# A change to a kernel

A Trainium2 kernel in Tile. Each change is traced through the code before it is run; then its result is given, and at the end why.

## The inputs

From the reference program:

~~~python
D_MODEL = 1024
BATCH = 1
SEQ = 128
DEPTH = 2
DEC_BATCH = 1
DEC_SEQ = 512
PAST_LEN = 128
GRID_W = 64
HEAD_DIM = 64
N_HEADS_A = 16
N_KV_A = 4
WINDOW = 128
BLOCK = 128
N_HEADS_B = 16
WIN_R = 8
WIN_C = 16
D_FF = 2816
CONV_W = 3
ROPE_BASE = 10000.0
EPS = 1e-6
SCALE = HEAD_DIM ** -0.5
N_A = (DEPTH + 1) // 2
N_B = DEPTH // 2
kernel_name = 'hybrid_prefix_diffusion_step'
_drawn_inputs = setup_inputs
def setup_inputs(seed: int = 0) -> dict:
    key = jax.random.key(seed)
    ks = jax.random.split(key, 26)
    f32 = jnp.float32
    def nrm(k, shape, scale):
        return jax.random.normal(k, shape, f32) * scale
    qkv_a = (N_HEADS_A + 2 * N_KV_A) * HEAD_DIM
    qkv_b = 3 * N_HEADS_B * HEAD_DIM
    return {
        'x_prompt': nrm(ks[0], (BATCH, SEQ, D_MODEL), 1.0),
        'x_sample': nrm(ks[1], (DEC_BATCH, DEC_SEQ, D_MODEL), 1.0),
        'cache_k_a': nrm(ks[2], (DEC_BATCH, N_A, PAST_LEN, N_KV_A, HEAD_DIM), 1.0),
        'cache_v_a': nrm(ks[3], (DEC_BATCH, N_A, PAST_LEN, N_KV_A, HEAD_DIM), 1.0),
        'cache_k_b': nrm(ks[4], (DEC_BATCH, N_B, PAST_LEN, N_HEADS_B, HEAD_DIM), 1.0),
        'cache_v_b': nrm(ks[5], (DEC_BATCH, N_B, PAST_LEN, N_HEADS_B, HEAD_DIM), 1.0),
        'c': nrm(ks[6], (DEC_BATCH, D_MODEL), 1.0),
        'c_ctx': nrm(ks[7], (D_MODEL,), 1.0),
        'norm_attn_w': 1.0 + nrm(ks[8], (DEPTH, D_MODEL), 0.05),
        'norm_ffn_w': 1.0 + nrm(ks[9], (DEPTH, D_MODEL), 0.05),
        'w_ada': nrm(ks[10], (DEPTH, D_MODEL, 6 * D_MODEL), D_MODEL ** -0.5),
        'b_ada': nrm(ks[11], (DEPTH, 6 * D_MODEL), 0.02),
        'w_qkv_a': nrm(ks[12], (N_A, D_MODEL, qkv_a), D_MODEL ** -0.5),
        'q_norm_a': 1.0 + nrm(ks[13], (N_A, HEAD_DIM), 0.05),
        'k_norm_a': 1.0 + nrm(ks[14], (N_A, HEAD_DIM), 0.05),
        'sink_a': nrm(ks[15], (N_A, N_HEADS_A), 0.5),
        'w_o_a': nrm(ks[16], (N_A, N_HEADS_A * HEAD_DIM, D_MODEL), (N_HEADS_A * HEAD_DIM) ** -0.5),
        'w_qkv_b': nrm(ks[17], (N_B, D_MODEL, qkv_b), D_MODEL ** -0.5),
        'q_norm_b': 1.0 + nrm(ks[18], (N_B, HEAD_DIM), 0.05),
        'k_norm_b': 1.0 + nrm(ks[19], (N_B, HEAD_DIM), 0.05),
        'rpb_b': nrm(ks[20], (N_B, N_HEADS_B, 2 * WIN_R - 1, 2 * WIN_C - 1), 0.5),
        'w_o_b': nrm(ks[21], (N_B, N_HEADS_B * HEAD_DIM, D_MODEL), (N_HEADS_B * HEAD_DIM) ** -0.5),
        'w_up': nrm(ks[22], (DEPTH, D_MODEL, 2 * D_FF), D_MODEL ** -0.5),
        'conv_w': nrm(ks[23], (DEPTH, CONV_W, 2 * D_FF), 0.5),
        'conv_b': nrm(ks[24], (DEPTH, 2 * D_FF), 0.02),
        'w_down': nrm(ks[25], (DEPTH, D_FF, D_MODEL), D_FF ** -0.5),
    }
def setup_inputs(seed=0):
    import zlib
    import numpy as np
    out = dict(_drawn_inputs(seed))
    spreads = {}
    factors = {'q_norm_a': 8.0, 'sink_a': 64.0, 'q_norm_b': 8.0, 'conv_b': 4.026}
    for name, (base, spread) in spreads.items():
        noise = np.random.default_rng([zlib.crc32(name.encode()), seed]).standard_normal(out[name].shape)
        drawn = base * np.exp(spread * noise) if base else spread * noise
        out[name] = __import__('jax').numpy.asarray(drawn.astype(out[name].dtype))
    for name, factor in factors.items():
        out[name] = (out[name] * factor).astype(out[name].dtype)
    return out
~~~

## The kernel

This version passes the check below. Parts that the changes do not touch are left out, as marked.

~~~python
from contextlib import ExitStack
from itertools import chain
import numpy as np
import concourse.bass as bass
import concourse.tile as tile
from concourse import bass_utils, mybir
from concourse.masks import make_identity
F32 = mybir.dt.float32
F32R = mybir.dt.float32r
AF = mybir.ActivationFunctionType
OP = mybir.AluOpType
AX = mybir.AxisListType
PSUM = bass.MemoryType.PSUM
DRAM = bass.MemoryType.DRAM
P = 128
D = 1024
NS = 512
T = 640
NT = 5
HD = 64
NF = 22
EPS = 1e-6
NEG = -1.0e30
TU = 47
PAT = {"A0": "QQQQQQQQATT", "A1": "QQAQAQQAQQTQT", "A2": "QQAQAQQAQQTQT", "A3": "QSQQQASQQSTQSQATA", "AT": "VSOVSOVSOVSOVOVO" "TVSOVSOTVSOVSOVOVO" "VSOVSOVSOVSOVO" "OOOVOV",
       "a0": "QSSQQVVVSASVQVQTVQQQTQ", "a1": "SSQVVQQAVSVQSQQVQTVQQT", "a2": "SSQQVVAQSVQQSVVQTQVQQT",
       "a3": "QVSSQQQAVSVVSVQVQQQTQT", "a4": "SSQQVVQSSQVAVQVVQTQQTQ",
       "b0": "QSVPQSQHPQVVQQQQ", "b1": "QSQPHPSQQVVQHQQHV", "b2": "QSHPQVSQHPVQHQQVQ",
       "b3": "HHQSVVHSQVQQPQHQPQ", "b4": "SHPQQQVSPQVQHVQQH", "BT": "SPOSPOVSPOVSPOVSPOVSPOV" "HPOHPOHOHOHOHOHOOO" "SOHVSOPHVSPOHVSPOHVSPOHHH" "SPOVSPOVSPOVSPOVSPO" "POOVOVOVOV"}
def _f(ap):
    return ap.bitcast(F32)
class Trunk:
    def __init__(self, nc, tc, I, O, ctx):
        self.nc, self.tc, self.I, self.O = nc, tc, I, O
        self.top = ctx
        self.act_pin = None
        self.chain = self.dma_chain = False
    def pool(self, ctx, name, bufs=1, space=None, side=None):
        kw = dict(name=name, bufs=bufs)
        if space is not None:
            kw["space"] = space
        if space is not DRAM:
            kw["reuse_waits"] = "tile"
        if side is not None:
            kw["side"] = side
        return ctx.enter_context(self.tc.tile_pool(**kw))
    def setup(self):
        nc, I = self.nc, self.I
        cp = self.cp = self.pool(self.top, "const")
        self.sm = self.pool(self.top, "small", bufs=4)
        self.ap = self.pool(self.top, "act", bufs=8)
        self.dp = self.pool(self.top, "dram", space=DRAM)
        craw = cp.tile([P, 8, 2], F32, name="craw")
        nc.sync.dma_start(craw, I["c2"])
        self.cT = cp.tile([P, 8, 2], F32, name="cT")
        silu = nc.scalar.activation(self.cT, craw, AF.Silu)
        self.pin_exp(silu)
        self.ident = cp.tile([P, P], F32, name="ident")
        make_identity(nc, self.ident)
        self.identr = cp.tile([P, P], F32R, name="identr")
        nc.vector.tensor_copy(self.identr, self.ident)
        self.normw = cp.tile([P, 2, 2, 8], F32, name="normw")
        nc.sync.dma_start(self.normw, I["normw"])
        self.bcol = cp.tile([P, 2, 48], F32, name="bcol")
        nc.sync.dma_start(self.bcol, I["bcol"])
        self.mcol = [cp.tile([P, 2, 48], F32, name=f"mcol{l}") for l in range(2)]
        self.abA = {}
        self.gd = self.dp.tile([2, 2, 2, D], F32, name="gd")
        e = cp.tile([P, 4], F32, name="e01f")
# ... lines 70 to 72 left out
        self.e01 = cp.tile([P, 2, 2], F32R, name="e01")
        nc.vector.tensor_copy(self.e01.rearrange("p a b -> p (a b)"), e)
    def pin_exp(self, after):
        ld = self.nc.scalar.preload_act_table_set("natural_log_exp_and_others")
        self.dep(ld, after)
        self.act_pin = ld
    def dep(self, ins, on):
        self.tc.add_manual_dep(
            ins.ins, on.ins.name,
            mybir.DependencyInfo(mybir.DependencyClass.NoSync, mybir.DependencyReason.DATA),
            reason="order")
    def dma(self, out, in_):
        i = self.nc.sync.dma_start(out, in_)
        if self.dma_chain:
            self.tc.keep_in_program_order(i)
        return i
    def mm(self, out, lhsT, rhs, start, stop):
        i = self.nc.tensor.matmul(out, lhsT, rhs, start=start, stop=stop)
        if self.chain:
            self.tc.keep_in_program_order(i)
        return i
    def tr(self, out, in_, idn):
        i = self.nc.tensor.transpose(out, in_, idn)
        if self.chain:
            self.tc.keep_in_program_order(i)
        return i
    def load_w(self, src, n, pool, lo_eng=None, stage=None):
        nc = self.nc
        sp, tag, bufs = stage or (pool, "wst", self.wst_bufs)
        size = self.w_size
        tiles = [(pool, F32R, "whi", "whi", self.w_bufs), (pool, F32R, "wlo", "wlo", self.w_bufs)]
        tiles.insert(0 if size == 768 else 2, (sp, F32, "wst", tag, bufs))
        m = {nm: q.tile([P, size], dt, name=nm, tag=tg, bufs=b)[:, 0:n] for q, dt, nm, tg, b in tiles}
        st, hi, lo = m["wst"], m["whi"], m["wlo"]
        self.dma(st, src)
        nc.scalar.activation(hi, st, AF.Copy)
        (lo_eng or nc.gpsimd).tensor_tensor(lo, st, _f(hi), OP.subtract)
        return hi, lo
    def ada_dve(self, l, n):
        nc, ad = self.nc, self.adp
        acc = ad.tile([P, 2, 512], F32, name="adacc", tag="adst", bufs=4)
        for i in range(4):
            st = ad.tile([P, 2, 512], F32, name="adst", tag="adst", bufs=4)
            nc.sync.dma_start(st, self.I["wada"][l, n, i])
            for k in range(2):
                kc = 2 * i + k
                for j in range(2):
                    col = self.cT[:, kc, j:j + 1]
                    if kc == 0:
                        ins = nc.vector.tensor_scalar(acc[:, j], st[:, k], col, None, op0=OP.mult)
                    else:
                        ins = nc.vector.scalar_tensor_tensor(acc[:, j], st[:, k], col, acc[:, j], op0=OP.mult, op1=OP.add)
                    self.tc.keep_in_program_order(ins)
            if i < 3:
                yield
        hi = ad.tile([P, 2, 512], F32R, name="adhi", tag="adst", bufs=4)
        lo = ad.tile([P, 2, 512], F32R, name="adlo", tag="adst", bufs=4)
        nc.scalar.activation(hi, acc, AF.Copy)
        nc.gpsimd.tensor_tensor(lo, acc, _f(hi), OP.subtract)
        ps = self.ps1("ps_ada")
        for q, (j, a) in enumerate(((0, hi), (0, lo), (1, hi), (1, lo))):
            self.mm(ps[0:2], self.e01[:, j], a[:, j], start=(q == 0), stop=(q == 3))
        row = ad.tile([2, 512], F32, name="adrow", tag="adrow", bufs=1)
# ... lines 136 to 138 left out
    def ada_tile(self, pool, l, n, i, tag="adst", bufs=4):
        st = pool.tile([P, 2, 512], F32, name="adst", tag=tag, bufs=bufs)
        self.dma(st, self.I["wada"][l, n, i])
        return st
    def ada_ahead(self, l, blocks, ahead):
        q = []
        for n in blocks:
            for i in range(4):
                q.append(self.ada_tile(self.adp, l, n, i))
                if len(q) > ahead:
                    yield q.pop(0)
        yield from q
    def ada_pe(self, l, n):
        nc, ad = self.nc, self.adp
        row = ad.tile([2, 512], F32, name="adrow", tag="adrow", bufs=1)
# ... lines 154 to 165 left out
    def ada_done(self, l, n, row):
        nc = self.nc
        if (n // 2) % 3 == 2:
            br = self.adp.tile([2, 512], F32, name="brow", tag="brow", bufs=1)
# ... lines 170 to 179 left out
    def ada_first(self, pool, order):
        for n in order:
            ps = self.psp.tile([P, 512], F32, name="ps_row", tag="mm", bufs=2)
            for i in range(4):
                w = self.ada_tile(pool, 0, n, i, "load", 13)
                for q in range(2):
                    self.mm(ps[0:2], self.cT[:, 2 * i + q], w[:, q], start=(i == 0 and q == 0), stop=(i == 3 and q == 1))
                if i == 3:
                    row = self.adp.tile([2, 512], F32, name="adrow", tag="adrow", bufs=1)
                    self.nc.vector.tensor_copy(row, ps[0:2])
                yield
            self.ada_done(0, n, row)
    def first_pre(self, x, t, xT, pool):
        nc = self.nc
        xn = pool.tile([P, D], F32, name="xn", tag="xn", bufs=2)
        ss = self.sm.tile([P, 1], F32, name="nss", tag="nss")
        nc.scalar.activation(xn, x, AF.Square, accum_out=ss)
        nc.vector.tensor_scalar(xn, x, self.rsqrt(ss, 1, D), None, op0=OP.mult)
        for h in range(2):
            ps = self.psp.tile([P, 4, P], F32, name="ps_nt", tag="sp"[h], bufs=2)
# ... lines 200 to 206 left out
    def first_post(self, xT, hT, h, a, b, lo_eng, pin=False):
        nc = self.nc
        A = self.abA[(0, 0)]
        for lo, hi, j in ((a, min(b, NS), 0), (max(a, NS), b, 1)):
# ... lines 211 to 221 left out
    def ada_scale(self, l, s, a=0, b=8):
        if a == 0:
            self.abA[(l, s)] = self.cp.tile([P, 2, 8], F32, name=f"abA{l}{s}")
        o = s * 24 + 8
        for j in range(2):
            self.nc.vector.scalar_tensor_tensor(self.abA[(l, s)][:, j, a:b], self.mcol[l][:, j, o + a:o + b], 1.0,
                                                self.normw[:, l, s, a:b], op0=OP.add, op1=OP.mult)
    def load_gate(self, l, s):
        g = self.xp.tile([P, 2, D], F32, name=f"gate{l}{s}", tag="gate", bufs=1)
        for j in range(2):
            self.nc.sync.dma_start(g[:, j], self.gd[l, s, j].partition_broadcast(P))
        return g
    def rsqrt(self, ss, n, d):
        out = []
        for _ in self.rsqrt_steps(ss, n, d, out):
            pass
        return out[0]
    def rsqrt_steps(self, ss, n, d, out):
        nc = self.nc
        a = self.sm.tile([P, 8], F32, name="rs_a", tag="rs_a")
        l = self.sm.tile([P, 8], F32, name="rs_l", tag="rs_l")
        r = self.sm.tile([P, 8], F32, name="rs_r", tag="rs_r")
        u = self.sm.tile([P, 8], F32, name="rs_u", tag="rs_u")
        a, l, r, u = a[:, :n], l[:, :n], r[:, :n], u[:, :n]
        nc.vector.tensor_scalar(a, ss, 1.0 / d, EPS, op0=OP.mult, op1=OP.add)
        yield
        i = nc.scalar.activation(l, a, AF.Ln)
        if self.act_pin is not None:
            self.dep(i, self.act_pin)
        nc.scalar.activation(l, l, AF.Exp, scale=-0.5)
        yield
        nc.vector.tensor_tensor(u, l, l, OP.mult)
        nc.vector.tensor_tensor(u, u, a, OP.mult)
        nc.vector.tensor_scalar(u, u, -0.5, 1.5, op0=OP.mult, op1=OP.add)
        nc.vector.tensor_tensor(r, l, u, OP.mult)
        out.append(r)
    def new_hT(self, nm):
        return [[self.ap.tile([P, 4, T], F32R, name=f"{nm}_{p}{h}", tag="act") for h in range(2)] for p in range(2)]
    def norm_pre(self, x, t, pool, perm=False, nt_bufs=1):
        nc = self.nc
        ps = self.psp.tile([P, 8, P], F32, name="ps_nt", tag="up", bufs=3)
        ss = self.sm.tile([P, 1], F32, name="nss", tag="nss")
        nc.scalar.activation(ps.rearrange("p a b -> p (a b)"), x, AF.Square, accum_out=ss)
        r = self.rsqrt(ss, 1, D)
        xn = pool.tile([P, D], F32, name="xn", tag="xn")
        nc.vector.tensor_scalar(xn, x, r, None, op0=OP.mult)
        idn = self.perm if (perm and t < 4) else self.ident
        for c in range(8):
            self.tr(ps[:, c], xn[:, c * P:(c + 1) * P], idn)
        return ps
    def norm_post(self, ps, l, s, t, hT, pool, perm=False):
        nc = self.nc
        j = 1 if t == 4 else 0
        tt = pool.tile([P, 8, P], F32, name="tt", tag="tt")
        A = self.abA[(l, s)]
        o = s * 24
        for h in range(2):
            for c in range(4 * h, 4 * h + 4):
                sc, sh = A[:, j, c:c + 1], self.mcol[l][:, j, o + c:o + c + 1]
                if h == 0:
                    nc.vector.tensor_scalar(tt[:, c], ps[:, c], sc, sh, op0=OP.mult, op1=OP.add)
                else:
                    nc.scalar.activation(tt[:, c], ps[:, c], AF.Identity, scale=sc, bias=sh)
            src = tt[:, 4 * h:4 * h + 4]
            if perm and t < 4:
                dst = [hT[p][h][:, :, 0:NS].rearrange("p k (q r) -> p k q r", r=8)[:, :, :, 2 * t:2 * t + 2]
                       for p in range(2)]
                src = src.rearrange("p k (q r) -> p k q r", r=2)
            else:
                dst = [hT[p][h][:, :, t * P:(t + 1) * P] for p in range(2)]
            nc.scalar.activation(dst[0], src, AF.Copy)
            nc.gpsimd.tensor_tensor(dst[1], src, _f(dst[0]), OP.subtract)
    def norm_chunk(self, x, l, s, t, hT, pool, perm=False):
        ps = self.norm_pre(x, t, pool, perm)
        self.norm_post(ps, l, s, t, hT, pool, perm)
    def mm3(self, out, lh, ll, rh, rl, first, last):
        mm = self.mm
        mm(out, lh, rh, first, False)
        mm(out, lh, rl, False, False)
        mm(out, ll, rh, False, last)
    def qkv(self, hT, W, t, post):
        ps = self.psp.tile([P, 512], F32, name="ps_mm", tag="mm", bufs=2)
        o = ps[:, 0:384]
        sl = slice(t * P, (t + 1) * P)
        for c in range(8):
            wh, wl = W[c // 2]
            k = c % 2
            self.mm3(o, hT[0][c // 4][:, c % 4, sl], hT[1][c // 4][:, c % 4, sl],
                     wh[:, k * 384:(k + 1) * 384], wl[:, k * 384:(k + 1) * 384], c == 0, c == 7)
            if c == 7:
                post(ps)
            yield
    def load_group(self, name, g, W=None, t=None):
        which = range(4) if t is None else {0: (0,), 1: (1,), 4: (2, 3)}[t]
        return (W or []) + [self.load_w(self.I[name][g, i], 768, self.wp) for i in which]
    def split_oT(self, of, by_token):
        nc = self.nc
        hi = self.ap.tile([P, 4, T], F32R, name="oh", tag="act")
        lo = self.ap.tile([P, 4, T], F32R, name="ol", tag="act")
        for i in range(5 if by_token else 4):
            o, h, l = (x[:, :, i * P:(i + 1) * P] if by_token else x[:, i] for x in (of, hi, lo))
            nc.scalar.activation(h, o, AF.Copy)
            nc.gpsimd.tensor_tensor(l, o, _f(h), OP.subtract)
        return hi, lo
    def load_o(self, name, part):
        src = self.I[name][part]
        return [[self.load_w(src[h][:, a:b], b - a, self.wp) for a, b in ((0, 768), (768, 1536), (1536, 2048))]
                for h in range(2)]
    O_PIECES = ((0, 0, 0, 512, 0),), ((0, 512, 0, 256, 1), (1, 0, 256, 256, 1)), ((1, 256, 0, 512, 2),), ((2, 0, 0, 512, 3),)
    def o_product(self, ps, hl, W, t):
        hi, lo = hl
        sl = slice(t * P, (t + 1) * P)
        for k in range(4):
            for w, a, o, n, _ in self.O_PIECES[k]:
                self.mm3(ps[:, o:o + n], hi[:, k, sl], lo[:, k, sl], W[w][0][:, a:a + n], W[w][1][:, a:a + n],
                         k == 0, k == 3)
            if k < 3:
                yield
    def o_first(self, l, wo, of, xsrc, xdst):
        nc = self.nc
        hl = self.split_oT(of, False)
        self.gateo = gate = self.ap.tile([P, 2, D], F32, name="gateo", tag="act")
        W = self.load_o(wo, 0)
        for j in range(2):
            nc.sync.dma_start(gate[:, j], self.gd[l, 0, j].partition_broadcast(P))
        ring = self.ap.tile([P, 5, 512], F32, name="xring", tag="act")
        n = 0
        for h in range(2):
            cs = slice(h * 512, (h + 1) * 512)
            for t in range(NT):
# ... lines 352 to 354 left out
                ps = self.psp.tile([P, 512], F32, name="ps_op", tag="mm", bufs=2)
# ... lines 356 to 360 left out
    def x_update(self, ps, x, t, h, gate, pool_add=True):
        nc = self.nc
        j = 1 if t == 4 else 0
        sl = slice(h * 512, (h + 1) * 512)
        tmp = self.xp.tile([P, 512], F32, name="xtmp", tag="xtmp", bufs=2)
        nc.vector.tensor_tensor(tmp, ps, gate[:, j, sl], OP.mult)
        (nc.gpsimd if pool_add else nc.vector).tensor_tensor(x[:, sl], x[:, sl], tmp, OP.add)
    def proj_part(self, hl, W, xs, t, gate):
        hi, lo = hl
        n = len(W)
        sl = slice(t * P, (t + 1) * P)
        for h in range(2):
            ps = self.psp.tile([P, 512], F32, name="ps_dn", tag="dn", bufs=2)
            cs = slice(h * 512, (h + 1) * 512)
            for k in range(n):
                self.mm3(ps, hi[:, k, sl], lo[:, k, sl], W[k][0][:, cs], W[k][1][:, cs], k == 0, k == n - 1)
            self.x_update(ps, xs[t], t, h, gate)
            yield h
    def a_setup(self, pin=False):
        nc, I, mp = self.nc, self.I, self.mp
        self.ptr = [self.ap.tile([P, 5, 512], F32R, name=f"ptr{i}", tag="act") for i in range(2)]
        self.ring = 0
        self.maskA = mp.tile([P, 768], F32, name="maskA")
        nc.sync.dma_start(self.maskA, I["maskA"])
        cs = mp.tile([P, 2, 512], F32, name="pexp", tag="pexp", bufs=self.pexp_bufs)
        cs = cs[:, 0].rearrange("p (v t d) -> p v t d", v=2, t=4)
        nc.sync.dma_start(cs, I["rope"])
        self.sink = mp.tile([P, 16], F32, name="sink")
        nc.sync.dma_start(self.sink, I["sink"].partition_broadcast(P))
        self.nsink = mp.tile([P, 16], F32, name="nsink")
        nc.vector.tensor_scalar(self.nsink, self.sink, -1.0, None, op0=OP.mult)
        wr = mp.tile([P, 2, 2, HD], F32, name="wrowA")
# ... lines 393 to 395 left out
        self.kva = mp.tile([P, 2, 4, HD], F32, name="kva")
# ... lines 397 to 399 left out
        for i, nm in enumerate("qk"):
            for v in range(2):
                tb = mp.tile([P, 4, HD], F32, name=f"rope{nm}{v}")
# ... lines 403 to 406 left out
    KPOS_A = {0: 0, 1: 128, 5: 256, 2: 384, 3: 512, 4: 640}
    def split_v(self, v, src, eng=None):
        nc = self.nc
        nc.scalar.activation(v[:, 0:HD], src, AF.Copy)
        (eng or nc.vector).tensor_tensor(v[:, HD:P], src, _f(v[:, 0:HD]), OP.subtract)
    def a_begin(self, g):
        nc, mp = self.nc, self.mp
        st = {}
        st["kT"] = mp.tile([P, 2, 768], F32R, name="kTa", tag="kTa", bufs=2)
        st["v"] = mp.tile([P, 6, P], F32R, name="va", tag="va", bufs=2)
        st["q"], st["d"] = {}, {}
        self.split_v(st["v"][:, 5], self.kva[:, 1, g], nc.gpsimd)
        st["c"] = self.a_ksplit(self.kva[:, 0, g])
        return st
    def a_ksplit(self, src):
        nc = self.nc
        kd = self.mp.tile([P, 2, 2, HD], F32R, name="kd", tag="kd", bufs=2)
        bc = src[:, None, :].to_broadcast([P, 2, HD])
        nc.scalar.activation(kd[:, 0], bc, AF.Copy)
        nc.gpsimd.tensor_tensor(kd[:, 1], bc, _f(kd[:, 0]), OP.subtract)
        return kd
    def a_kplace(self, st, kd, b):
        ps = self.psp.tile([P, 512], F32, name="ps_tr", tag="tr", bufs=1)
        for i in range(2):
            self.tr(ps[:, i * P:(i + 1) * P].bitcast(F32R), kd[:, i].rearrange("p a d -> p (a d)"), self.identr)
        o = self.KPOS_A[b]
        self.nc.scalar.activation(st["kT"][:, :, o:o + P], ps[:, 0:256].rearrange("p (a d) -> p a d", a=2), AF.Copy)
    def a_place(self, st, t):
# ... lines 435 to 439 left out
        pt = self.psp.tile([P, 512], F32, name="ps_tr", tag="tr", bufs=1)
        for h in range(4):
            self.tr(pt[:, h * P:(h + 1) * P].bitcast(F32R), qd[:, h], self.identr)
        qT = self.mp.tile([P, 4, P], F32R, name="qTa", tag="qTa", bufs=self.qT_bufs)
# ... lines 444 to 446 left out
    def a_post(self, st, g, t, ps):
        nc, mp = self.nc, self.mp
        sq = mp.tile([P, 320], F32, name="sqa", tag="t2a", bufs=2)
        nc.scalar.activation(sq, ps[:, 0:320], AF.Square)
        self.split_v(st["v"][:, t], ps[:, 320:384])
        t1 = mp.tile([P, 5, HD], F32, name="t1a", tag="t1a", bufs=1)
        hd = "p (h d) -> p h d"
        if t < 4:
            t2 = mp.tile([P, 5, HD], F32, name="t2a", tag="t2a", bufs=2)
# ... lines 456 to 472 left out
        else:
# ... lines 474 to 476 left out
            ko = self.sm.tile([P, 2, HD], F32, name="kvo", tag="kvo", bufs=1)
            nc.scalar.activation(ko[:, 1], ps[:, 320:384], AF.Copy)
        ss = self.sm.tile([P, 8], F32, name="ssa", tag="ssa")
# ... lines 480 to 486 left out
        qd = mp.tile([P, 4, P], F32R, name="qd", tag="qd", bufs=2)
# ... lines 488 to 490 left out
    A_WIN = {0: (0, 3, 384, (0, 1, 5)), 1: (0, 4, 128, (0, 1, 5, 2)), 2: (128, 4, 128, (1, 5, 2, 3)),
             3: (256, 3, 0, (5, 2, 3)), 4: (640, 1, 0, (4,))}
    def a_score(self, st, g, b, sc):
# ... lines 494 to 497 left out
        nm = self.sm.tile([P, 4], F32, name="anm", tag="anm")
        l = self.sm.tile([P, 4], F32, name="al", tag="al")
        es = self.sm.tile([P, 4], F32, name="aes", tag="aes")
        sk = self.sink[:, g * 4:g * 4 + 4]
        for h in range(4):
            ps = self.psp.tile([P, 512], F32, name="ps_s", tag="s", bufs=2)
# ... lines 504 to 513 left out
            if h % 2 == 0:
                pe = mp.tile([P, 2, 512], F32, name="pexp", tag="pexp", bufs=self.pexp_bufs)
# ... lines 516 to 528 left out
    def a_pv(self, st, g, b, sc, of):
# ... lines 530 to 533 left out
        po = self.psp.tile([P, 512], F32, name="ps_o", tag="o", bufs=1)
        pts = []
        lag = min(2, nb)
        for i in range(nb + lag):
# ... lines 538 to 542 left out
            if i < nb:
                pp = self.psp.tile([P, 512], F32, name="ps_p", tag="p", bufs=2)
# ... lines 545 to 559 left out
    KU_B = {0: (1,), 1: (3,), 2: (5,), 3: (0, 6), 4: (8,), 5: (2, 4, 7)}
    def b_scratch(self, r):
        nc = self.nc
        if r == 0:
            self.toep = self.dp.tile([16, 8, TU * 8], F32, name="toep")
            self.btab = self.dp.tile([P, 16, 256], F32, name="btab")
        if r < 8:
            self.dma(self.toep[:, r].rearrange("h (u k) -> h u k", k=8), self.I["rpbp"][:, :, 7 - r:15 - r])
        else:
            qc = r - 8
            self.dma(self.btab[qc * 8:qc * 8 + 8],
                              self.toep.rearrange("h r u -> r h u")[:, :, (15 - qc) * 8:(15 - qc) * 8 + 256])
    def b_setup(self):
        nc, I, mp = self.nc, self.I, self.mp
        self.qTr = self.ap.tile([P, 2, 2, T], F32R, name="qTr", tag="act")
        self.hsb = self.ap.tile([P, NT, 3, P], F32R, name="hsb", tag="act")
        self.ring = 0
        self.maskB = mp.tile([P, 3, 2, P], F32, name="maskB")
        nc.sync.dma_start(self.maskB, I["maskB"])
        wr = mp.tile([P, 2, HD], F32, name="wrowB")
        nc.sync.dma_start(wr, I["wrowB"].partition_broadcast(P))
        nc.vector.tensor_scalar(wr[:, 0], wr[:, 0], -HD ** -0.5, None, op0=OP.mult)
        self.wB = mp.tile([P, 2, 2, HD], F32, name="wB")
        for i in range(2):
            nc.vector.tensor_copy(self.wB[:, i], wr[:, i][:, None, :].to_broadcast([P, 2, HD]))
        self.bv = mp.tile([P, 9, P], F32, name="bv")
        nc.gpsimd.memset(self.bv, 0.0)
    def b_begin(self, G):
        nc, mp, I = self.nc, self.mp, self.I
        st = {"h": [None, None]}
        st["y"] = mp.tile([P, NT, 4, HD], F32, name="yb", tag="yb", bufs=2)
        st["v"] = [mp.tile([P, 6, P], F32R, name="vb", tag="vb", bufs=self.vb_bufs) for _ in range(2)]
        st["kvc"] = kvc = mp.tile([P, 2, 2, HD], F32, name="kvc", tag="kvc", bufs=1)
        nc.sync.dma_start(kvc[:, 0], I["ckb"][:, 2 * G:2 * G + 2])
        nc.sync.dma_start(kvc[:, 1], I["cvb"][:, 2 * G:2 * G + 2])
        st["kc"] = kc = mp.tile([P, 2, 2, HD], F32R, name="kcb", tag="kcb", bufs=2)
# ... lines 596 to 600 left out
    def b_post(self, st, G, t, ps):
# ... lines 602 to 609 left out
        if t == 4:
            vo = self.sm.tile([P, 2, HD], F32, name="kvo", tag="kvo", bufs=1)
            nc.scalar.activation(vo, ps[:, 256:384].rearrange("p (h d) -> p h d", d=HD), AF.Copy)
        ss = self.sm.tile([P, 8], F32, name="ssa", tag="ssa")
# ... lines 614 to 619 left out
    def b_head(self, st, e):
# ... lines 621 to 634 left out
        kT = mp.tile([P, 9, P], F32R, name="kTb", tag="kTb", bufs=2)
        hd["qT"], hd["kT"], hd["ready"], hd["blocks"] = qT, kT, False, 0
        hd["ph"] = mp.tile([P, 13, P], F32R, name="phb", tag="phb", bufs=self.ptb_bufs)
        hd["pl"] = mp.tile([P, 13, P], F32R, name="plb", tag="plb", bufs=self.ptb_bufs)
        yield
        for t in (5, 3, 0, 1, 2, 4):
            ps = self.psp.tile([P, 512], F32, name="ps_tr", tag="tr", bufs=1)
# ... lines 642 to 666 left out
    B_WIN = {0: (0, 0, (0, 1, 2)), 1: (1, 6, (0, 2, 1)), 2: (3, 6, (0, 2, 1)), 3: (5, 3, (0, 1, 2))}
    BV = ((0, 2, 1, 0), (6, 9, 2, 1), (3, 5, 1, 2))
    def b_bias(self, h, w):
        if w == 0:
            self.base = self.mp.tile([P, 256], F32, name="bbase", tag="bbase", bufs=1)
            self.nc.sync.dma_start(self.base, self.btab[:, h])
        a, z, step, m = self.BV[w]
        b2 = self.base.rearrange("p (u k) -> p u k", u=2)
        self.nc.gpsimd.tensor_tensor(self.bv[:, a:z:step], self.maskB[:, m], b2, OP.subtract)
    def b_score(self, st, i):
# ... lines 677 to 679 left out
        ps = self.psp.tile([P, 512], F32, name="ps_s", tag="s", bufs=2)
        m = self.sm.tile([P, 1], F32, name="bm", tag="bm")
        l = self.sm.tile([P, 1], F32, name="bl", tag="bl")
# ... lines 683 to 698 left out
        pe = mp.tile([P, 384], F32, name="peb", tag="peb", bufs=self.peb_bufs)
# ... lines 700 to 703 left out
    def b_pt(self, st, i, pe, n, order):
        nc = self.nc
        pp = self.psp.tile([P, 512], F32, name="ps_p", tag="p", bufs=2)
        for k, u in enumerate(order):
            self.tr(pp[:, k * P:(k + 1) * P], pe[:, u * P:(u + 1) * P], self.ident)
        o = i * 3
        nu = n // P
        ph, pl = st["ph"][:, o:o + nu], st["pl"][:, o:o + nu]
        st["blocks"] += 1
        p3 = pp[:, 0:n].rearrange("p (u k) -> p u k", k=P)
        nc.scalar.activation(ph, p3, AF.Copy)
        nc.vector.tensor_tensor(pl, p3, _f(ph), OP.subtract)
    def b_out(self, head, sts, of):
        nc = self.nc
        G, e = head // 2, head % 2
        st = sts[G]["h"][e]
        assert st["blocks"] == 5
        v = st["v"]
        po = self.psp.tile([P, 512], F32, name="ps_o", tag="o", bufs=1)
# ... lines 723 to 727 left out
        for kb, out, sel in jobs:
            for a in (st["ph"], st["pl"]):
                self.mm(out, v[:, kb], sel(a), start=(n == 0), stop=(n == 9))
                n += 1
            if n in (4, 8):
                yield
        hp = 64 * e
        dst = of[hp:hp + 64, G % 4, 0:NS].rearrange("p (r c) -> p c r", r=8)
        src = po.rearrange("p (c r) -> p c r", r=8)
        nc.scalar.activation(dst, src[0:64], AF.Copy)
        nc.vector.tensor_tensor(dst, dst, src[64:128], OP.add)
        yield
        pq = self.psp.tile([P, 512], F32, name="ps_o", tag="o", bufs=1)
        for k, a in enumerate((st["ph"], st["pl"])):
            self.mm(pq[:, 0:256], v[:, 4], a[:, 11:13].rearrange("p u k -> p (u k)"), start=(k == 0), stop=(k == 1))
        dst = of[hp:hp + 64, G % 4, NS:T]
        nc.scalar.activation(dst, pq[0:64, 128:256], AF.Copy)
        nc.vector.tensor_tensor(dst, dst, pq[64:128, 128:256], OP.add)
        yield
    def up(self, hT, W, out):
        ps = self.psp.tile([P, 1024], F32, name="ps_up", tag="up", bufs=3)
        out.append(ps[:, 192:832])
        for h in range(2):
            o = ps[:, 192 + h * 320:512 + h * 320]
            sl = slice(h * 320, (h + 1) * 320)
            for c in range(8):
                ws = slice(c * P, (c + 1) * P)
                hh, hl = hT[0][c // 4][:, c % 4, sl], hT[1][c // 4][:, c % 4, sl]
                mm = self.mm
                mm(o, W[0][:, ws], hh, start=(c == 0), stop=False)
                mm(o, W[0][:, ws], hl, start=False, stop=False)
                mm(o, W[1][:, ws], hh, start=False, stop=(c == 7))
            yield
    def conv(self, u, f, pool):
        nc = self.nc
        z = pool.tile([P, T], F32, name="z", tag="z", bufs=self.z_bufs)
        w = self.convc[:, f]
        nc.scalar.activation(z, u, AF.Identity, scale=w[:, 1:2], bias=w[:, 3:4])
        for a, b in ((0, NS), (NS, T)):
            nc.vector.scalar_tensor_tensor(z[:, a + 1:b], u[:, a:b - 1], w[:, 0:1], z[:, a + 1:b], op0=OP.mult, op1=OP.add)
            nc.vector.scalar_tensor_tensor(z[:, a:b - 1], u[:, a + 1:b], w[:, 2:3], z[:, a:b - 1], op0=OP.mult, op1=OP.add)
        return z
    def ffn(self, l, hT, xs, groups, first, after):
        nc, fp = self.nc, self.fp
        gate = None
        f = 0
        for gi, n in enumerate(groups):
            gh = self.ap.tile([P, 4, T], F32R, name="gh", tag="act")
            gl = self.ap.tile([P, 4, T], F32R, name="gl", tag="act")
            for k in range(n):
                zz = []
                for ff in (f + k, f + k + NF):
                    if first:
                        u = first.pop(0)
                    else:
                        u = []
                        for _ in self.up(hT, self.load_w(self.I["wup"][l, ff], 1024, self.wp), u):
                            pass
                    zz.append(self.conv(u[0], ff, fp))
                    after("up", gi, k)
                silu = nc.scalar.activation(zz[0], zz[0], AF.Silu)
                nc.vector.tensor_tensor(zz[0], zz[0], zz[1], OP.mult)
                nc.scalar.activation(gh[:, k], zz[0], AF.Copy)
                nc.gpsimd.tensor_tensor(gl[:, k], zz[0], _f(gh[:, k]), OP.subtract)
            last = gi == len(groups) - 1
            if last:
                self.pin_exp(silu)
            W = [self.load_w(self.I["wdown"][l, f + k], 1024, self.wp) for k in range(n)]
# ... lines 796 to 798 left out
            for t in range(NT):
                for h in self.proj_part((gh, gl), W, xs, t, gate):
                    if last:
                        after("x", t, h)
                    elif t == 2 and h == 0:
                        after("up", gi, 0)
    def ps1(self, name):
        return self.psp.tile([P, 512], F32, name=name, tag=self.tag1, bufs=self.tag1_bufs)
def body(nc, tc, I, O):
    with ExitStack() as top:
        k = Trunk(nc, tc, I, O, top)
        k.setup()
        adactx = top.enter_context(ExitStack())
        k.adp = k.pool(adactx, "ada")
        xin = [I["x"][t * P:(t + 1) * P] for t in range(NT)]
        c2 = top.enter_context(ExitStack())
        k.wst_bufs, k.w_bufs, k.w_size = 2, 6, 768
        cw = top.enter_context(ExitStack())
        k.wp = k.pool(cw, "wa")
        k.psp = k.pool(c2, "psa", space=PSUM)
        k.tag1, k.tag1_bufs = "tr", 1
        k.chain = k.dma_chain = True
        hT = k.new_hT("hA")
        with ExitStack() as c1:
            sp = k.pool(c1, "start", side="right")
            xT = [k.ap.tile([P, 4, T], F32, name=f"xT{h}", tag="act") for h in range(2)]
            xt, W, sts = [], [], []
            xs_at = {1: 0, 2: 1, 3: 2, 4: 3, 5: 4}
            pre_at = {4: 0, 5: 1, 6: 2, 7: 3, 8: 4}
            for i, _ in enumerate(k.ada_first(sp, (0, 2, 1, 3))):
                if i in xs_at:
                    xt.append(sp.tile([P, D], F32, name="x0", tag="load", bufs=13))
                    k.dma(xt[-1], xin[xs_at[i]])
                if i in pre_at:
                    k.first_pre(xt[pre_at[i]], pre_at[i], xT, sp)
                if i in (9, 10, 11, 12):
                    W.append(k.load_w(I["wqa"][0, i - 9], 768, k.wp, None, (sp, "load", 13)))
                if i == 10:
                    k.ada_scale(0, 0, 0, 4)
# ... lines 838 to 848 left out
        with c2:
# ... lines 850 to 857 left out
            k.xd = [k.dp.tile([NT, P, D], F32, name=f"xd{i}") for i in range(3)]
            place = iter(())
            for n in range(21):
# ... lines 861 to 866 left out
                if n in (4, 14):
                    ofs.append(k.ap.tile([P, 4, T], F32, name="of", tag="act"))
# ... lines 869 to 874 left out
                if g < 4:
                    place = iter(())
                    st = sts[g]
                    gens["Q"] = k.qkv(hT, W, t, lambda ps: k.a_post(st, g, t, ps)) if n else q0
                    place = k.a_place(st, t)
                    run(gens, PAT[f"A{n}" if n < 4 else f"a{t}"])
# ... lines 881 to 887 left out
                if 5 <= n < 17:
                    k.b_scratch(2 * n - 10)
                    k.b_scratch(2 * n - 9)
                if g < 3 and t in (0, 1, 4):
                    Wn = k.load_group("wqa", g + 1, Wn if t else None, t)
                if t == 4 and g < 3:
                    W = Wn
            k.chain = False
            for _ in steps:
                pass
            k.ada_scale(0, 1)
        finish_layer(k, 0, "woa", ofs[1], k.xd[0], cw)
        adactx.close()
        mixer_b(nc, k, tc, top, k.hT_next)
def mixer_b(nc, k, tc, top, hT):
        I = k.I
        with ExitStack() as c2:
            k.wst_bufs, k.w_bufs, k.w_size = 2, 6, 768
            cw = top.enter_context(ExitStack())
            k.wp = k.pool(cw, "wb")
            k.mp = k.pool(c2, "mixb", side="right")
            k.psp = k.pool(c2, "psb", space=PSUM)
            k.tag1, k.tag1_bufs = "tr", 1
            k.vb_bufs, k.ptb_bufs, k.peb_bufs = 6, 2, 3
            W = k.load_group("wqb", 0)
            k.b_setup()
            for w in range(3):
                k.b_bias(0, w)
            ofs, sts, sc = [], [], None
            k.chain = True
            heads = iter(())
            outs = iter(())
            scs = {}
            def score(u):
                st, e, i = sts[u // 10], u // 5 % 2, u % 5
                scs[u] = k.b_score(st["h"][e], i)
                if i in (1, 3, 4) and u < 75:
                    k.b_bias(u // 5 + 1, (1, 3, 4).index(i))
                yield
            def pt(u):
                k.b_pt(sts[u // 10]["h"][u // 5 % 2], u % 5, *scs.pop(u))
                yield
            for s in range(41):
# ... lines 931 to 935 left out
                if s in (9, 29):
                    ofs.append(k.ap.tile([P, 4, T], F32, name="of", tag="act"))
# ... lines 938 to 941 left out
                for u in (base - 2, base - 1):
                    if 0 <= u < 80 and u % 5 == 4:
                        outs = chain(outs, k.b_out(u // 5, sts, ofs[u // 40]))
                gens["V"] = outs
                if G < 8:
                    st = sts[G]
                    gens["Q"] = k.qkv(hT, W, t, lambda ps: k.b_post(st, G, t, ps))
                    run(gens, PAT[f"b{t}"], only="HV")
                else:
# ... lines 951 to 956 left out
                    run(gens, PAT["BT"])
                if G < 7 and t in (0, 1, 4):
                    Wn = k.load_group("wqb", G + 1, Wn if t else None, t)
                if t == 4:
                    W = Wn
            k.chain = False
        finish_layer(k, 1, "wob", ofs[1], k.xd[2], cw)
def run(gens, order, only=""):
    for c in order:
        next(gens[c], None)
    for c, g in gens.items():
        if c not in only and c != "A":
            for _ in g:
                pass
def ada_queue(k, l, blocks, how):
    for n in blocks:
        yield from how(l, n)
def finish_layer(k, l, wo, of, xsrc, cw):
    nc = k.nc
    with ExitStack() as c:
        k.xp = k.pool(c, f"x{l}", side="right")
        k.fp = k.pool(c, f"ffn{l}", side="right")
        if l == 1:
            k.adp = k.pool(c, "ada2", side="right")
        k.psp = k.pool(c, f"psf{l}", space=PSUM)
        k.tag1, k.tag1_bufs = "dn", 2
        k.z_bufs = 4
        if l == 0:
            pm = k.perm = k.cp.tile([P, P], F32, name="perm")
# ... lines 986 to 988 left out
            nc.vector.tensor_copy(dv[:, 7], sv[:, 0])
        xs = []
        for t in range(NT):
            x = k.xp.tile([P, D], F32, name="x", tag="x", bufs=5)
            nc.sync.dma_start(x, xsrc[t])
            xs.append(x)
        hl = k.split_oT(of, l == 0)
        W = k.load_o(wo, 1)
        hT = k.new_hT(f"hF{l}")
        k.convc = k.fp.tile([P, 44, 4], F32, name="convc")
        nc.sync.dma_start(k.convc, k.I["conv"][l])
        k.chain = True
        pre = {}
        def norm(t):
            k.norm_post(k.norm_pre(xs[t], t, k.fp), l, 1, t, hT, k.fp)
        for t, h in ((0, 0), (1, 0), (2, 0), (0, 1), (1, 1), (3, 0), (2, 1), (3, 1), (4, 0), (4, 1)):
            ps = k.psp.tile([P, 512], F32, name="ps_dn", tag="dn", bufs=2)
            for _ in k.o_product(ps, hl, W[h], t):
                pass
            k.x_update(ps, xs[t], t, h, k.gateo, pool_add=False)
            if h == 1 and t > 0:
                norm(t - 1)
        cw.close()
        k.wst_bufs, k.w_bufs, k.w_size = 2, 5, 1024
        k.wp = k.pool(c, f"wf{l}")
        first = [], []
        ups = [k.up(hT, k.load_w(k.I["wup"][l, i * NF], 1024, k.wp), first[i]) for i in range(2)]
        next(ups[0])
        norm(4)
        next(ups[1])
        for u in ups:
            for _ in u:
                pass
        first = list(first)
        k.chain = False
        if l == 0:
            steps = ada_queue_l0(k)
        else:
            steps = ada_queue(k, 1, range(10, 12), k.ada_dve)
        def after(kind, a, b):
            if kind == "up":
                next(steps, None)
            elif l == 0:
                if b == 1:
                    if a == 0:
                        for _ in steps:
                            pass
                        k.ada_scale(1, 0)
                        k.ada_scale(1, 1)
                        k.hT_next = k.new_hT("hB")
                    nc.sync.dma_start(k.xd[1][a], xs[a])
                    k.norm_chunk(xs[a], 1, 0, a, k.hT_next, k.fp, perm=True)
            else:
                sl = slice(b * 512, (b + 1) * 512)
                if a < 4:
                    nc.sync.dma_start(k.O["out_1_dram"][0, a * P:(a + 1) * P, sl], xs[a][:, sl])
                else:
                    nc.sync.dma_start(k.O["out_0_dram"][0, :, sl], xs[a][:, sl])
        k.ffn(l, hT, xs, (4, 4, 4, 4, 4, 2), first, after)
def ada_queue_l0(k):
    yield from ada_queue(k, 0, range(10, 12), k.ada_dve)
    yield from ada_queue(k, 1, range(0, 10), k.ada_dve)
_OUTS = [(1, 128, 1024), (1, 512, 1024), (1, 1, 128, 4, 64), (1, 1, 128, 4, 64), (1, 1, 128, 16, 64), (1, 1, 128, 16, 64)]
def layout(i):
# ... lines 1053 to 1096 left out
    for b in (0, 1, 3):
        cq, ck = qc + 16 * b, kc + 16 * b
        cs = np.clip(cq - 8, 0, 48)
        m.append(np.where((ck >= cs) & (ck < cs + 16), f(0), f(-NEG)))
    o["maskB"] = np.stack(m, 1).reshape(P, 3, 2, P)
    return {k: np.ascontiguousarray(v, dtype=f) for k, v in o.items()}
def kernel(**inputs):
    import concourse.bacc as _bacc
    nc = _bacc.Bacc("TRN2", target_bir_lowering=False, num_devices=1)
    arrays, I, O = {}, {}, {}
    for name, a in layout(inputs).items():
        arrays[f"in_{name}_dram"] = a
        I[name] = nc.dram_tensor(f"in_{name}_dram", a.shape, mybir.dt.from_np(a.dtype), kind="ExternalInput").ap()
    for i, shape in enumerate(_OUTS):
        n = f"out_{i}_dram"
        O[n] = nc.dram_tensor(n, shape, F32, kind="ExternalOutput").ap()
    with tile.TileContext(nc, schedule_with_timeline_sim=True) as tc:
        body(nc, tc, I, O)
    r = bass_utils.run_bass_kernel_spmd(nc, [arrays], core_ids=[0])
    return tuple(r.results[0][f"out_{i}_dram"] for i in range(len(_OUTS)))
~~~

## The check

Each version is built for the chip and then run in the instruction-level simulator with its race detector on. The run must end, and the outputs must be finite and agree with the reference within bounds. A version can fail by a data race, a semaphore race, a deadlock, NaN or inf, wrong values, a read of memory that it has not written, or a refusal by the build. The simulator fills memory that was never written with NaN and refuses most reads of bytes that still belong to an earlier tile. Tile gives a tile its slot at its first write; tiles of one tag take their slots in the order in which the code first writes them, while other ready work may be reordered; a deadlock over slots is found when the kernel is built.

## Change 1, to the kernel above

~~~diff
--- before.py
+++ after.py
@@ -27,6 +27,8 @@
        "a3": "QVSSQQQAVSVVSVQVQQQTQT", "a4": "SSQQVVQSSQVAVQVVQTQQTQ",
        "b0": "QSVPQSQHPQVVQQQQ", "b1": "QSQPHPSQQVVQHQQHV", "b2": "QSHPQVSQHPVQHQQVQ",
        "b3": "HHQSVVHSQVQQPQHQPQ", "b4": "SHPQQQVSPQVQHVQQH", "BT": "SPOSPOVSPOVSPOVSPOVSPOV" "HPOHPOHOHOHOHOHOOO" "SOHVSOPHVSPOHVSPOHVSPOHHH" "SPOVSPOVSPOVSPOVSPO" "POOVOVOVOV"}
+STOP = None
+ORD = "00 10 20 01 11 21 n0 30 n1 40 w0 n2 31 41 w1 u0 n3d w2 u1 n4d u2 u0 u1 u2"
 def _f(ap):
     return ap.bitcast(F32)
 class Trunk:
@@ -98,12 +100,13 @@
         return i
     def load_w(self, src, n, pool, lo_eng=None, stage=None):
         nc = self.nc
-        sp, tag, bufs = stage or (pool, "wst", self.wst_bufs)
         size = self.w_size
-        tiles = [(pool, F32R, "whi", "whi", self.w_bufs), (pool, F32R, "wlo", "wlo", self.w_bufs)]
-        tiles.insert(0 if size == 768 else 2, (sp, F32, "wst", tag, bufs))
-        m = {nm: q.tile([P, size], dt, name=nm, tag=tg, bufs=b)[:, 0:n] for q, dt, nm, tg, b in tiles}
-        st, hi, lo = m["wst"], m["whi"], m["wlo"]
+        if isinstance(stage, bass.AP):
+            st = stage
+        else:
+            sp, tag, bufs = stage or (pool, "wst", self.wst_bufs)
+            st = sp.tile([P, size], F32, name="wst", tag=tag, bufs=bufs)[:, 0:n]
+        hi, lo = (pool.tile([P, size], F32R, name=nm, tag=nm, bufs=self.w_bufs)[:, 0:n] for nm in ("whi", "wlo"))
         self.dma(st, src)
         nc.scalar.activation(hi, st, AF.Copy)
         (lo_eng or nc.gpsimd).tensor_tensor(lo, st, _f(hi), OP.subtract)
@@ -257,17 +260,22 @@
         out.append(r)
     def new_hT(self, nm):
         return [[self.ap.tile([P, 4, T], F32R, name=f"{nm}_{p}{h}", tag="act") for h in range(2)] for p in range(2)]
-    def norm_pre(self, x, t, pool, perm=False, nt_bufs=1):
-        nc = self.nc
-        ps = self.psp.tile([P, 8, P], F32, name="ps_nt", tag="up", bufs=3)
+    def norm_stat(self, x, pool):
+        nc = self.nc
+        xn = pool.tile([P, D], F32, name="xn", tag="xn", bufs=self.xn_bufs)
         ss = self.sm.tile([P, 1], F32, name="nss", tag="nss")
-        nc.scalar.activation(ps.rearrange("p a b -> p (a b)"), x, AF.Square, accum_out=ss)
-        r = self.rsqrt(ss, 1, D)
-        xn = pool.tile([P, D], F32, name="xn", tag="xn")
-        nc.vector.tensor_scalar(xn, x, r, None, op0=OP.mult)
+        nc.scalar.activation(xn, x, AF.Square, accum_out=ss)
+        nc.vector.tensor_scalar(xn, x, self.rsqrt(ss, 1, D), None, op0=OP.mult)
+        return xn
+    def norm_tr(self, xn, t, perm=False, dn=False):
+        if dn:
+            ps = [self.psp.tile([P, 4, P], F32, name="ps_nt", tag="dn", bufs=2) for _ in range(2)]
+        else:
+            ps = self.psp.tile([P, 8, P], F32, name="ps_nt", tag="up", bufs=3)
+            ps = ps[:, 0:4], ps[:, 4:8]
         idn = self.perm if (perm and t < 4) else self.ident
         for c in range(8):
-            self.tr(ps[:, c], xn[:, c * P:(c + 1) * P], idn)
+            self.tr(ps[c // 4][:, c % 4], xn[:, c * P:(c + 1) * P], idn)
         return ps
     def norm_post(self, ps, l, s, t, hT, pool, perm=False):
         nc = self.nc
@@ -279,9 +287,9 @@
             for c in range(4 * h, 4 * h + 4):
                 sc, sh = A[:, j, c:c + 1], self.mcol[l][:, j, o + c:o + c + 1]
                 if h == 0:
-                    nc.vector.tensor_scalar(tt[:, c], ps[:, c], sc, sh, op0=OP.mult, op1=OP.add)
+                    nc.vector.tensor_scalar(tt[:, c], ps[h][:, c % 4], sc, sh, op0=OP.mult, op1=OP.add)
                 else:
-                    nc.scalar.activation(tt[:, c], ps[:, c], AF.Identity, scale=sc, bias=sh)
+                    nc.scalar.activation(tt[:, c], ps[h][:, c % 4], AF.Identity, scale=sc, bias=sh)
             src = tt[:, 4 * h:4 * h + 4]
             if perm and t < 4:
                 dst = [hT[p][h][:, :, 0:NS].rearrange("p k (q r) -> p k q r", r=8)[:, :, :, 2 * t:2 * t + 2]
@@ -292,7 +300,7 @@
             nc.scalar.activation(dst[0], src, AF.Copy)
             nc.gpsimd.tensor_tensor(dst[1], src, _f(dst[0]), OP.subtract)
     def norm_chunk(self, x, l, s, t, hT, pool, perm=False):
-        ps = self.norm_pre(x, t, pool, perm)
+        ps = self.norm_tr(self.norm_stat(x, pool), t, perm)
         self.norm_post(ps, l, s, t, hT, pool, perm)
     def mm3(self, out, lh, ll, rh, rl, first, last):
         mm = self.mm
@@ -747,16 +755,18 @@
     def up(self, hT, W, out):
         ps = self.psp.tile([P, 1024], F32, name="ps_up", tag="up", bufs=3)
         out.append(ps[:, 192:832])
+        w = 1024 if len(W) == 1 else 768
         for h in range(2):
             o = ps[:, 192 + h * 320:512 + h * 320]
             sl = slice(h * 320, (h + 1) * 320)
             for c in range(8):
-                ws = slice(c * P, (c + 1) * P)
+                wh, wl = W[c * P // w]
+                ws = slice(c * P % w, c * P % w + P)
                 hh, hl = hT[0][c // 4][:, c % 4, sl], hT[1][c // 4][:, c % 4, sl]
                 mm = self.mm
-                mm(o, W[0][:, ws], hh, start=(c == 0), stop=False)
-                mm(o, W[0][:, ws], hl, start=False, stop=False)
-                mm(o, W[1][:, ws], hh, start=False, stop=(c == 7))
+                mm(o, wh[:, ws], hh, start=(c == 0), stop=False)
+                mm(o, wh[:, ws], hl, start=False, stop=False)
+                mm(o, wl[:, ws], hh, start=False, stop=(c == 7))
             yield
     def conv(self, u, f, pool):
         nc = self.nc
@@ -781,7 +791,7 @@
                         u = first.pop(0)
                     else:
                         u = []
-                        for _ in self.up(hT, self.load_w(self.I["wup"][l, ff], 1024, self.wp), u):
+                        for _ in self.up(hT, [self.load_w(self.I["wup"][l, ff], 1024, self.wp)], u):
                             pass
                     zz.append(self.conv(u[0], ff, fp))
                     after("up", gi, k)
@@ -811,6 +821,15 @@
         adactx = top.enter_context(ExitStack())
         k.adp = k.pool(adactx, "ada")
         xin = [I["x"][t * P:(t + 1) * P] for t in range(NT)]
+        if STOP == "B":
+            hT = k.new_hT("hB")
+            for a in hT[0] + hT[1]:
+                nc.vector.memset(_f(a), 0.0)
+            for r in range(24):
+                k.b_scratch(r)
+            adactx.close()
+            mixer_b(nc, k, tc, top, hT)
+            return
         c2 = top.enter_context(ExitStack())
         k.wst_bufs, k.w_bufs, k.w_size = 2, 6, 768
         cw = top.enter_context(ExitStack())
@@ -896,6 +915,8 @@
             for _ in steps:
                 pass
             k.ada_scale(0, 1)
+            if STOP == "A":
+                return
         finish_layer(k, 0, "woa", ofs[1], k.xd[0], cw)
         adactx.close()
         mixer_b(nc, k, tc, top, k.hT_next)
@@ -960,6 +981,8 @@
                 if t == 4:
                     W = Wn
             k.chain = False
+            if STOP == "B":
+                return
         finish_layer(k, 1, "wob", ofs[1], k.xd[2], cw)
 def run(gens, order, only=""):
     for c in order:
@@ -998,27 +1021,39 @@
         k.convc = k.fp.tile([P, 44, 4], F32, name="convc")
         nc.sync.dma_start(k.convc, k.I["conv"][l])
         k.chain = True
-        pre = {}
-        def norm(t):
-            k.norm_post(k.norm_pre(xs[t], t, k.fp), l, 1, t, hT, k.fp)
-        for t, h in ((0, 0), (1, 0), (2, 0), (0, 1), (1, 1), (3, 0), (2, 1), (3, 1), (4, 0), (4, 1)):
+        k.xn_bufs = 2
+        xns = {}
+        def norm(t, where):
+            k.norm_post(k.norm_tr(xns.pop(t), t, dn=where == "d"), l, 1, t, hT, k.fp)
+        def product(t, h):
             ps = k.psp.tile([P, 512], F32, name="ps_dn", tag="dn", bufs=2)
             for _ in k.o_product(ps, hl, W[h], t):
                 pass
             k.x_update(ps, xs[t], t, h, k.gateo, pool_add=False)
-            if h == 1 and t > 0:
-                norm(t - 1)
+            if h == 1:
+                xns[t] = k.norm_stat(xs[t], k.fp)
+        first = [], [], []
+        ups = []
+        ust = k.ap.tile([P, 4 * T], F32, name="ust", tag="act")
+        for c_ in ORD.split():
+            i = int(c_[1])
+            if c_[0] == "n":
+                norm(i, c_[-1])
+            elif c_[0] == "w":
+                src = k.I["wup"][l, (0, NF, 1)[i]]
+                stage = ust[:, 768 * i:768 * i + 768], (ust[:, 2304:2560] if i == 0 else None)
+                ups.append(k.up(hT, [k.load_w(src[:, a:b], b - a, k.wp, None, s)
+                                     for a, b, s in ((0, 768, stage[0]), (768, 1024, stage[1]))], first[i]))
+            elif c_[0] == "u":
+                next(ups[i])
+            else:
+                product(int(c_[0]), i)
+        for u in ups:
+            for _ in u:
+                pass
         cw.close()
         k.wst_bufs, k.w_bufs, k.w_size = 2, 5, 1024
         k.wp = k.pool(c, f"wf{l}")
-        first = [], []
-        ups = [k.up(hT, k.load_w(k.I["wup"][l, i * NF], 1024, k.wp), first[i]) for i in range(2)]
-        next(ups[0])
-        norm(4)
-        next(ups[1])
-        for u in ups:
-            for _ in u:
-                pass
         first = list(first)
         k.chain = False
         if l == 0:
@@ -1027,7 +1062,8 @@
             steps = ada_queue(k, 1, range(10, 12), k.ada_dve)
         def after(kind, a, b):
             if kind == "up":
-                next(steps, None)
+                if (a, b) not in ((0, 0), (0, 1)):
+                    next(steps, None)
             elif l == 0:
                 if b == 1:
                     if a == 0:
@@ -1110,7 +1146,7 @@
     for i, shape in enumerate(_OUTS):
         n = f"out_{i}_dram"
         O[n] = nc.dram_tensor(n, shape, F32, kind="ExternalOutput").ap()
-    with tile.TileContext(nc, schedule_with_timeline_sim=True) as tc:
+    with tile.TileContext(nc) as tc:
         body(nc, tc, I, O)
     r = bass_utils.run_bass_kernel_spmd(nc, [arrays], core_ids=[0])
     return tuple(r.results[0][f"out_{i}_dram"] for i in range(len(_OUTS)))
~~~

### Trace

1. The diff, hunk by hunk.
- `STOP = None` and `ORD`: new names; the `STOP` branches cover early returns.
- `load_w`: `stage` may be an AP; the three tiles are otherwise unchanged in tags (`wst`, `whi`, `wlo`).
- `norm_pre` splits into `norm_stat` (tag `xn`, `xn_bufs`; Square now lands in SBUF) and `norm_tr` (tag `up` or two tiles of `dn`). `norm_post` indexes a pair, which `norm_chunk` passes on.
- `up`: takes a list of weight pieces. `ffn` passes a one-element list.
- `finish_layer`: work follows `ORD`, three `up` products precede `cw.close()`, and `ust` (tag `act`) stages weights.
- `after`: skips `next(steps)` for `(0, 0)` and `(0, 1)`.
- `TileContext` loses `schedule_with_timeline_sim=True`.

2. `STOP` is `None`, so neither `STOP == "A"` nor `"B"` holds. Those hunks are inert.

3. Weight pieces in `up`: `len(W) == 2` gives w = 768. For c = 0, `W[0]`, columns 0:128; c = 5 gives 640, `W[0]`, 640:768; c = 6 gives 768 // 768 = 1, columns 0:128; c = 7, 128:256. The second piece is 256 wide, so all indices fit. With one piece, c = 7 gives 896:1024 of 1024.

4. Staging. `ust` has 4 * 640 = 2560 floats. i = 0 takes 0:768 and 2304:2560; i = 1 takes 768:1536; i = 2 takes 1536:2304. They are disjoint. The `None` pieces use `wst` with `w_size` 768, still the value in force. A slice of a tile is an AP, so the `isinstance` branch is taken.

5. Does `ust` get an `act` slot out of 8? Live around `w0`: `gateo`, `of`, `oh`, `ol` and four `hF` tiles, which is 8. `of` is last read in `split_oT`, well before, so `ust` takes its slot. The `hF` tiles are first written at `n0`, ahead of `w0`. Later `gh`/`gl` get the slots of `oh`, `ol`, `gateo` and `ust`. No cycle.

6. `whi`/`wlo` have 6 slots, filled by `load_o(wo, 1)`. `W[0]` is last used by `40`, before `w0`, which frees three: `w0` takes two, and `w1` takes the third plus one of `W[1]`, freed by `41`, which stands before `w1`. `w2` takes the last two. Matmuls are kept in program order, and none waits for a later one.

7. `xn` has 2 slots. `01` and `11` fill them; `21` calls `norm_stat` for t = 2 before `n0` has read `xn` 0. Does that block? The Square of t = 2 needs `xn` 0 released, which needs the `n0` transposes. Those need `xn` 0 ready, a free `up` slot and the matmuls of `21`; none needs `xn` 2. As other ready work may go ahead, it closes. Stat 3 and stat 4 come after `n1` and `n2`.

8. PSUM: `up` 3 × 2 banks and `dn` 2 × 1 bank make 8. `n0`, `n1`, `n2` use the three `up` slots; `u0`, `u1`, `u2` reuse them in that order after each `norm_post`. `n3d` and `n4d` take both `dn` slots once the products are evacuated. `u0` half 0 reads tokens 0:320, so it needs t = 0, 1, 2, which are done. The second halves follow `n4d`. In each `up` tile the halves 192:512 and 512:832 fall in different banks, so one `start` does not clear the other's bits, as the Trainium skill's PSUM page says of the 2 KiB zero region.

9. Space in `finish_layer`, per partition: act 81920; ada 16384 + 2048 + 2048 = 20480; x 20480 + 8192 + 4096 = 32768; ffn 704 + 4096 + 8192 + 10240 = 23232; `wf` 40960 + 8192 = 49152. Sum 207552. Const, with 32-byte padding: craw 64, cT 64, ident 512, identr 512, normw 128, bcol 384, mcol 768, four abA 256, e01f 32, e01 32, perm 512 = 3264. Small: nss 128, four rs tags 512, kvo 512, ssa 128, five further tags 640 = 1920. Total 212736 against about 212,800. It fits by about 100 bytes on the printed tiles; tiles in left-out lines cannot be counted, so this stays a risk.

10. `first` order: `src = k.I["wup"][l, (0, NF, 1)[i]]`. `ffn` pops for ff = 0, 22, then k = 1: ff = 1; 23 is loaded. The three match.

11. The skipped steps. `steps` begins in layer 0 with `ada_queue(k, 0, range(10, 12), k.ada_dve)` and in layer 1 with blocks 10, 11. Who consumes their result? `ada_done` acts on `(n // 2) % 3 == 2`, so blocks 4, 5 and 10, 11 yield the gate rows; 10, 11 are the only ones for `gd[l, 1]`, 512 columns each. `load_gate` reads `self.gd[l, s, j]`, all 1024 columns. In `ffn`, `gate = None` at the top, and `proj_part(..., gate)` of gi = 0 indexes `gate[:, j, sl]`, so the gate must be loaded inside the left-out lines 796 to 798 of the first group, before its t loop.

12. How many steps run before that? One `ada_dve` has three yields printed (`if i < 3: yield`), with lines 136 to 138 left out. Without a closing yield, block 10 finishes on pull 4 and block 11 on pull 7; with one, block 11 finishes by pull 8. Before the change, group 0 had 4 k × 2 = 8 calls `after("up", 0, k)`: enough either way. Now k = 0 and k = 1 pull nothing, so only k = 2, 3 pull: 4. After 4 pulls block 10 is finished at best, and block 11 has at most its first quarter. The only other call for gi = 0, `after("up", gi, 0)`, comes inside the t loop and is skipped too.

13. Can something else fill columns 512:1024 of `gd[0, 1]`? `gd` is a DRAM tile from `dp`, and no printed line clears it. Blocks 10, 11 of layer 0 appear only in `ada_queue_l0`. Tile follows the order in which the code traces accesses: a read traced before the write becomes a write-after-read, so the later write of block 11 waits for the read and does not feed it. Half of `gate` is therefore loaded from bytes never written, filled with NaN. `x_update` then does `tmp = ps * gate` and adds it to `x`, on columns 512:1024 at h = 1. The lines 796 to 798 could only save this by draining `steps`, which `ffn` does not hold; it has only `after`.

14. The scheduler flag: its removal can change the order that the scheduler picks; the printed dependences hold under any order. Its effect on slots cannot be traced further.

15. Weighing. The shortfall of steps 11 to 13 is met on every schedule, in layer 0's first feed-forward group: the gate's second half is NaN and reaches the residual, so a non-finite value is expected before any comparison. The same fault could be classed as a read of unwritten memory, but the DRAM bytes hold NaN and no released tile is involved. The tight space and the scheduler change are only possible faults. The forecast is failure by NaN.

Verdict before the run: it produces NaN or inf (chance of passing: 14 in 100).

### Result

The version produced NaN or inf.

~~~text
NonfiniteError: gd_84 has 65536 nan elements, 50%
~~~

## Trying a fix

Steps 11 to 13 found this. Each 128 × 1024 broadcast of `gd` has 131072 elements, so the message's 65536 nan elements, 50%, are block 11's 512 columns. A repair must restore eight pulls before the gate load, keeping the early skips.

~~~diff
--- before.py
+++ after.py
@@ -1064,5 +1064,6 @@
             if kind == "up":
                 if (a, b) not in ((0, 0), (0, 1)):
-                    next(steps, None)
+                    for _ in range(2 if a == 0 else 1):
+                        next(steps, None)
             elif l == 0:
                 if b == 1:
~~~

In group 0, k = 2 and k = 3 make four calls, and two pulls in each give eight, the number before the change. Both blocks then finish before the gate load, with or without a closing yield, in both layers. Sizes and the order of `adst` writes stay. Denser pulls may meet a slot deadlock, and wrong values hidden by the NaN remain possible, but neither shows in the printed lines. Chance of passing: 86 in 100.

The patched version passed the check.

The run confirms that pulling twice at k = 2 and k = 3 is enough in both layers; the patched version was not run on a chip. The patch cures the fault and keeps the early skips, giving up only single-step spacing there. "must restore eight pulls" is exact only if a closing yield stands in the left-out lines 136 to 138 of `ada_dve`: without one, seven suffice. The place of the gate load is likewise left out.

## Why change 1 failed

The rule comes from the code: the generator `steps` advances only when `after` pulls it, and Tile gives the gate load only those writes to `self.gd[l, 1]` that are traced before it. Before the change, the eight `after("up", 0, k)` calls of the k loop protected these lines, since each one pulled.

A chip would be harmed by the code's own order: the load takes whatever that DRAM holds, and the later write of block 11 comes too late (not run).

The trace in hindsight. Steps 11 to 13 decided it, and they hold. The message names `gd` at the load, before the residual that step 13 follows. These steps rested partly on left-out lines of `ffn`, `ada_done` and `ada_dve`; step 12 covered both yield counts. The patched version keeps the staging, `ORD`, the skip at k = 0 and k = 1 and the dropped `schedule_with_timeline_sim=True`. Its pass settles, for the build and the simulator, the doubts of steps 5 to 9 and 14. It shows that the pools of step 9 fit, though not by how many bytes.

To carry over. When a change skips or delays pulls of a generator that does background work, count the pulls left before the first reader of its result and compare them with the number of pulls that the last write needs.
